# A change to a kernel

A Trainium2 kernel in raw Bass. Each change is traced through the code before it is run; then its result is given, and at the end why.

## The inputs

From the reference program:

~~~python
D_MODEL = 2048
BATCH = 1
SEQ = 1024
DEPTH = 2
CHUNK = 64
WINDOW = 128
WINDOW_CHUNKS = WINDOW // CHUNK
HEAD_DIM = 64
N_Q_HEADS = 16
N_KV_HEADS = 2
Q_PER_KV = N_Q_HEADS // N_KV_HEADS
D_ATTN = N_Q_HEADS * HEAD_DIM
D_KV = N_KV_HEADS * HEAD_DIM
D_RNN = 1024
N_RNN_BLOCKS = 16
RNN_BLOCK = D_RNN // N_RNN_BLOCKS
D_MIX = D_ATTN + D_RNN
D_IN = D_ATTN + 2 * D_KV + D_ATTN + D_RNN + D_RNN
CONV_WIDTH = 4
LRU_C = 8.0
ROPE_THETA = 10000.0
EPS = 1e-6
NEG_INF = -1e30
kernel_name = "hymba_swa_sink_rglru_hybrid"
_drawn_inputs = setup_inputs
def setup_inputs(seed: int = 0) -> dict:
    key = jax.random.key(seed)
    ks = jax.random.split(key, 16)
    f32 = jnp.float32
    x = jax.random.normal(ks[0], (BATCH, SEQ, D_MODEL), f32)
    norm_gain = 1.0 + 0.01 * jax.random.normal(ks[1], (DEPTH, D_MODEL), f32)
    w_in = jax.random.normal(ks[2], (DEPTH, D_MODEL, D_IN), f32) * D_MODEL ** -0.5
    conv_w = jax.random.normal(ks[3], (DEPTH, CONV_WIDTH, D_RNN), f32) * CONV_WIDTH ** -0.5
    conv_b = 0.01 * jax.random.normal(ks[4], (DEPTH, D_RNN), f32)
    w_rgate = jax.random.normal(ks[5], (DEPTH, N_RNN_BLOCKS, RNN_BLOCK, RNN_BLOCK), f32) * RNN_BLOCK ** -0.5
    b_rgate = 0.01 * jax.random.normal(ks[6], (DEPTH, D_RNN), f32)
    w_igate = jax.random.normal(ks[7], (DEPTH, N_RNN_BLOCKS, RNN_BLOCK, RNN_BLOCK), f32) * RNN_BLOCK ** -0.5
    b_igate = 0.01 * jax.random.normal(ks[8], (DEPTH, D_RNN), f32)
    a_c = jax.random.uniform(ks[9], (DEPTH, D_RNN), f32, minval=0.9, maxval=0.999)
    a0 = a_c ** (1.0 / LRU_C)
    lru_param = jnp.log(a0) - jnp.log1p(-a0)
    sinks = jax.random.normal(ks[10], (DEPTH, N_Q_HEADS), f32)
    w_out = jax.random.normal(ks[11], (DEPTH, D_MIX, D_MODEL), f32) * D_MIX ** -0.5
    final_gain = 1.0 + 0.01 * jax.random.normal(ks[12], (D_MODEL,), f32)
    return {"x": x, "norm_gain": norm_gain, "w_in": w_in, "conv_w": conv_w, "conv_b": conv_b,
            "w_rgate": w_rgate, "b_rgate": b_rgate, "w_igate": w_igate, "b_igate": b_igate,
            "lru_param": lru_param, "sinks": sinks, "w_out": w_out, "final_gain": final_gain}
def setup_inputs(seed=0):
    import zlib
    import numpy as np
    out = dict(_drawn_inputs(seed))
    spreads = {}
    factors = {'norm_gain': 8.0,
     'b_rgate': 8.0,
     'b_igate': 8.0,
     'sinks': 8.0,
     'final_gain': 33.621,
     'conv_b': 3.488}
    for name, (base, spread) in spreads.items():
        noise = np.random.default_rng([zlib.crc32(name.encode()), seed]).standard_normal(out[name].shape)
        drawn = base * np.exp(spread * noise) if base else spread * noise
        out[name] = __import__('jax').numpy.asarray(drawn.astype(out[name].dtype))
    for name, factor in factors.items():
        out[name] = (out[name] * factor).astype(out[name].dtype)
    return out
~~~

## The kernel

This version passes the check below. Parts that the changes do not touch are left out, as marked.

~~~python
from contextlib import ExitStack
import numpy as np
import concourse.bass as bass
from concourse import mybir
F32 = mybir.dt.float32
F32R = mybir.dt.float32r
ALU = mybir.AluOpType
ACT = mybir.ActivationFunctionType
AX_X = mybir.AxisListType.X
P = 128
DEPTH = 2
D = 2048
SEQ = 1024
TOK = 512
HALVES = SEQ // TOK
HD = 64
CH = 64
NCH = TOK // CH
KT = D // P
AT = 8
RT = 8
NKV = 2
TPK = AT // NKV
CW = 4
GW = 256
KU = 2
UPG = KT // KU
PG = 17
# ... lines 29 to 39 stand in the diff
O0 = PG * UPG
TILES = 2 * (PG + OG)
# ... lines 42 to 46 left out
X_EARLY = 8
# ... lines 48 to 51 left out
SS = (9, 2)
# ... lines 53 to 55 left out
NB = NCH * NKV
# ... lines 57 to 60 left out
XQ = 166
XS = O0 + (OG - 1) * UPG + 1
# ... lines 63 to 66 left out
C_GAIN, C_SINK, C_CW, C_CB, C_BR, C_BI, C_LAM, NPAR = 0, 16, 24, 56, 64, 72, 80, 88
def build(nc, xt, w, gates, par, fgain, cossin, ident, out):
    with ExitStack() as ctx:
        def sb(name, shape, dt=F32):
            return ctx.enter_context(nc.sbuf_tensor(name, [P, *shape], dt))
        def sem(name):
            return ctx.enter_context(nc.semaphore(name))
        operand = sb("operand", [KT, 2, TOK], F32R)
        x = sb("x", [KT, TOK])
        mixed = sb("mixed", [KT, TOK])
        q = sb("q", [AT, TOK])
        wraw = sb("wraw", [RING, KU * GW])
        wcut = sb("wcut", [RING, 2, KU * GW], F32R)
        kpad = sb("kpad", [2 * NKV, CH + TOK])
        vfeat = sb("vfeat", [CH + TOK])
        vtok = sb("vtok", [NCH, P])
        tab = sb("tab", [2, TOK])
        xcut = sb("xcut", [2, TOK], F32R)
        rstd = sb("rstd", [TOK])
# ... lines 86 to 90 left out
        xc = sb("xc", [TOK])
        sqr = sb("sqr", [2, TOK])
        mu = sb("mu", [TOK])
        acc = sb("acc", [TOK])
        gw = sb("gw", [GRING, 2, HD])
        gwcut = sb("gwcut", [2, 2, P], F32R)
# ... lines 97 to 100 left out
        pars = sb("pars", [DEPTH, NPAR])
        fg = sb("fg", [KT])
        idn = sb("idn", [P])
        ones = sb("ones", [P])
        mask = sb("mask", [CH])
        eps = sb("eps", [2])
        stat = sb("stat", [4, TPK])
# ... lines 108 to 113 stand in the diff
        ps_v = ctx.enter_context(nc.psum_tensor("ps_v", [P, TPK, CH], F32))
# ... lines 115 to 120 stand in the diff
        tab_in = sem("tab_in")
        gw_in = [sem(f"gw_in{i}") for i in range(GRING)]
        out_done = sem("out_done")
        out_done_p = sem("out_done_p")
        unit_done = sem("unit_done")
        ss_done = sem("ss_done")
# ... lines 127 to 131 left out
        w_hi = sem("w_hi")
# ... lines 133 to 135 left out
        sq_done = sem("sq_done")
        gained = sem("gained")
        early_sq = sem("early_sq")
        root_done = sem("root_done")
# ... lines 140 to 152 left out
        w_lo = sem("w_lo")
        op_lo = sem("op_lo")
# ... lines 155 to 158 left out
        rstd_done = sem("rstd_done")
# ... lines 160 to 168 left out
        scan_done = sem("scan_done")
        mixed_done = sem("mixed_done")
        out_ready = sem("out_ready")
# ... lines 172 to 180 stand in the diff
        def at_evac(h, l, t):
            return h * (DEPTH * TILES) + (l * TILES + t + 5)
        def at_op(h, l, mix, k):
            return h * (DEPTH * 2 * KT) + (l * 2 * KT + mix * KT + k + 1)
        def at_acc(h, n):
            return h * (3 * KT - X_EARLY - 2) + (n - X_EARLY)
        def at_sq(h, n):
            return h * (3 * KT - X_EARLY) + (n - X_EARLY)
        def bank_of(l, tile):
# ... lines 190 to 281 stand in the diff
                        for n, (a, b) in enumerate(((0, 0), (0, 1), (1, 0))):
                            if (kk, m, n) == (KU - 1, 1, 2) and s + 1 < SLOTS and STREAM[s + 1][1] == 0:
                                pe.wait_ge(evac, h * (DEPTH * TILES) + (l * TILES + 2 * STREAM[s + 1][0] + 2))
                            last = pe.matmul(bank[:, :], wcut[:, u % RING, a, c:c + P], operand[:, k, b, :],
                                             start=(k == 0 and n == 0), stop=(k == KT - 1 and n == 2))
# ... lines 287 to 292 stand in the diff
            def last_sum_of_squares(h):
                pe.wait_ge(acc_done, at_acc(h, KT * (DEPTH + 1) - 2))
                pe.wait_ge(pt_done, per_layer(h, DEPTH - 1, NB, NB))
                pe.matmul(ps_ss, ones[:, :], acc[:, :], start=True, stop=False)
                for k in (KT - 2, KT - 1):
                    pe.wait_ge(sq_done, at_sq(h, KT * DEPTH + k + 1))
                    last = pe.matmul(ps_ss, ones[:, :], sqr[:, k % 2, :], start=False, stop=k == KT - 1)
                last.then_inc(ss_done, 1)
# ... lines 301 to 332 left out
            def values(h, l, b):
                kv, c = b // NCH, b % NCH
                pe.wait_ge(pt_done, per_layer(h, l, NB, b + 1))
                if b > 0:
                    pe.wait_ge(attn_done, per_layer(h, l, NB, b))
# ... lines 338 to 341 left out
            def gate(h, l, j, which):
# ... lines 343 to 349 left out
                    pe.wait_ge(r_done, per_layer(h, l, RT, j + 1))
                for i, (a, b) in enumerate(((0, 0), (0, 1), (1, 0))):
# ... lines 352 to 361 stand in the diff
                            v_transposes(h, l, (s - VT_TR) // 2)
                        for b in range(NB):
# ... lines 364 to 367 left out
                        if s in S0:
                            scores(h, l, S0.index(s))
# ... lines 370 to 389 stand in the diff
                               scale=pars[:, gain, C_GAIN + k:C_GAIN + k + 1]).then_inc(op_hi, 1)
            def mixed_hi(h, l, k):
                n = GATES.index(("ga", k) if k < AT else ("gr", k - AT))
                act.wait_ge(mixed_done, per_layer(h, l, KT, n + 1))
                act.wait_ge(unit_done, at_unit(h, l, O0 - UPG + k // KU))
                act.activation(operand[:, k, 0, :], mixed[:, k, :], ACT.Copy).then_inc(op_hi, 1)
# ... lines 396 to 402 stand in the diff
                    act.wait_ge(acc_done, at_acc(h, i - 1))
                if k < 2 and n > 0:
# ... lines 405 to 416 stand in the diff
                to = gt[:, :] if k == 0 else gy[:, k % 2, :]
# ... lines 418 to 426 stand in the diff
                    act.wait_ge(k_done, per_layer(h, l, 5, 4))
                if n > 1:
                    act.wait_ge(q_done, per_layer(h, l, AT, n - 1) + 1)
                for quad in range(4):
                    src, dst = 32 * quad, 32 * (quad ^ 1)
                    act.activation(gy[dst:dst + 32, 1, :], bank_of(l, tile)[src:src + 32, :],
                                   ACT.Copy).then_inc(shift_done, 1)
            def key_cross(h, l):
                act.wait_ge(k_done, per_layer(h, l, 5, 4))
                for kv in range(NKV):
                    a, b = HD * kv, HD * (1 - kv)
                    act.activation(kpad[b:b + HD, NKV * kv + 1 - kv, :],
                                   kpad[a:a + HD, NKV * kv + kv, :], ACT.Copy).then_inc(cross_done, 1)
            def v_copy(h, l, i):
                act.wait_ge(vt_done, per_layer(h, l, 2, i + 1) + 1)
                act.activation(vtok[:, 4 * i:4 * i + 4, :], ps_t[:, :, :], ACT.Copy, scale=0.5).then_inc(vtok_done, 1)
# ... lines 443 to 447 left out
            def exponent(h, l, b):
# ... lines 449 to 452 left out
                for t in range(TPK):
                    act.activation(prob[:, t, :], ps_s[:, t, :], ACT.Exp, scale=HD ** -0.5,
                                   bias=stat[:, 1, t:t + 1], accum_out=stat[:, 3, t:t + 1]).then_inc(exp_done, 1)
# ... lines 456 to 472 left out
            def conv_hi(h, l, j):
                act.wait_ge(conv_done, per_layer(h, l, RT, j + 1))
                act.wait_ge(g_done, per_layer(h, l, 2 * RT, 2 * j) + 2 * GRING)
                act.activation(xcut[:, 0, :], xc[:, :], ACT.Copy).then_inc(xc_hi, 1)
            def rnn_r(h, l, j):
# ... lines 478 to 480 left out
                act.activation(r_in, ps_g[:, :], ACT.Tanh, scale=0.5,
                               bias=pars[:, l, C_BR + j:C_BR + j + 1]).then_inc(r_done, 1)
            def rnn_i(h, l, j):
                act.wait_ge(g_done, per_layer(h, l, 2 * RT, 2 * j + 2) + 2 * GRING)
                if j > 0:
                    act.wait_ge(scan_done, per_layer(h, l, RT, j))
                act.activation(i_in, ps_g[:, :], ACT.Tanh, scale=0.5,
# ... lines 488 to 493 stand in the diff
                act.activation(r_in, acc[:, :], ACT.Square).then_inc(a_done, 1)
# ... lines 495 to 522 stand in the diff
                        if l == 0 and s > 0 and s % 2 == 0 and X_EARLY + s <= KT:
                            for k in (X_EARLY + s - 2, X_EARLY + s - 1):
                                square(h, 0, k)
# ... lines 526 to 561 left out
                            if s == R0[j] + 6:
                                rnn_a(h, l, j)
# ... lines 564 to 588 stand in the diff
            dve.sem_inc(q_done, 1)
            dve.sem_inc(gw_lo, 2 * GRING)
            dve.memset(mask[:, :], NEG).then_inc(dve_set, 1)
            dve.memset(eps[:, :], EPS).then_inc(dve_set, 1)
# ... lines 593 to 608 stand in the diff
                dve.wait_ge(op_hi, at_op(h, l, 0, k))
                src, gain = (x if l == 1 else mixed), l % DEPTH
                dve.scalar_tensor_tensor(operand[:, k, 1, :], src[:, k, :], pars[:, gain, C_GAIN + k:C_GAIN + k + 1],
                                         operand[:, k, 0, :].bitcast(F32), ALU.mult, ALU.subtract).then_inc(op_lo, 1)
            def mixed_lo(h, l, k):
                dve.wait_ge(op_hi, at_op(h, l, 1, k))
                dve.tensor_tensor(operand[:, k, 1, :], mixed[:, k, :], operand[:, k, 0, :].bitcast(F32),
                                  ALU.subtract).then_inc(op_lo, 1)
            def add_square(h, n, k):
                i = n * KT + k
# ... lines 619 to 624 stand in the diff
                    ins = dve.tensor_copy(acc[:, :], sqr[:, 0, :])
                else:
                    dve.wait_ge(acc_done, at_acc(h, i))
                    ins = dve.tensor_tensor(acc[:, :], acc[:, :], sqr[:, k % 2, :], ALU.add)
                ins.then_inc(acc_done, 1)
            def add_early_square(h, k):
                dve.wait_ge(early_sq, h * X_EARLY + (X_EARLY + k + 1))
                if k > 1:
                    dve.wait_ge(early_acc, h * (X_EARLY - 1) + (X_EARLY - 1 + k - 1))
# ... lines 634 to 645 stand in the diff
                dve.tensor_tensor(gy[:, 1, :], gy[:, 1, :], tab[:, 1, :], ALU.mult).then_inc(evac, 1)
                dve.wait_ge(evac, at_evac(h, l, tile))
            def group_done(h, l, tile):
                dve.wait_ge(unit_done, at_unit(h, l, STREAM.index((tile // 2, UPG - 1))))
            def keys(h, l):
                group_done(h, l, EV_K)
                rope(h, l, 0, EV_K)
                dve.wait_ge(s_done, per_layer(h, l, NB, 1))
                for kv in range(NKV):
                    a = HD * kv
                    dve.tensor_copy(kpad[a:a + HD, NKV * kv + kv, 0:CH], khist[a:a + HD, l, :]).then_inc(k_done, 1)
                    dve.tensor_tensor(kpad[a:a + HD, NKV * kv + kv, CH:CH + TOK], gy[a:a + HD, 0, :],
                                      gy[a:a + HD, 1, :], ALU.add).then_inc(k_done, 1)
# ... lines 659 to 675 left out
            def gate_in(h, l, n):
                tile = tile_of(*GATES[n])
                group_done(h, l, tile)
                dve.tensor_tensor(gy[:, n % 2, :], bank_of(l, tile)[:, :], rstd[:, :], ALU.mult).then_inc(evac, 1)
            def silu(h, l, n):
                dve.wait_ge(gt_done, per_layer(h, l, KT, n + 1))
                dve.scalar_tensor_tensor(gy[:, n % 2, :], gt[:, :], 1.0, gy[:, n % 2, :],
                                         ALU.add, ALU.mult).then_inc(gate_done, 1)
            def gated(h, l, n):
                what, t = GATES[n]
                dve.wait_ge(gate_done, per_layer(h, l, KT, n + 1))
                if what == "ga":
                    dve.wait_ge(attn_done, per_layer(h, l, NB, NCH * (t // TPK + 1)))
                else:
                    dve.wait_ge(scan_done, per_layer(h, l, RT, t + 1))
                k = t if what == "ga" else AT + t
                dve.tensor_tensor(mixed[:, k, :], mixed[:, k, :], gy[:, n % 2, :], ALU.mult).then_inc(mixed_done, 1)
# ... lines 693 to 710 stand in the diff
            def conv(h, l, j):
                group_done(h, l, tile_of("xr", j))
                dve.tensor_copy(xr[:, 0:CW - 1], chist[:, l, j, :])
                dve.tensor_tensor(xr[:, CW - 1:], bank_of(l, tile_of("xr", j))[:, :], rstd[:, :], ALU.mult).then_inc(evac, 1)
                dve.wait_ge(evac, at_evac(h, l, tile_of("xr", j)))
                dve.tensor_copy(chist[:, l, j, :], xr[:, TOK:TOK + CW - 1])
            def taps(h, l, j, part):
                for c in (0, 1) if part == 0 else range(2, CW):
                    wc = pars[:, l, C_CW + CW * j + c:C_CW + CW * j + c + 1]
# ... lines 720 to 728 stand in the diff
                n = l * RT + j
                dve.wait_ge(gw_hi, h * (2 * DEPTH * RT) + (2 * n + 2))
                for a in (0, HD):
                    dve.tensor_tensor(gwcut[a:a + HD, 1, :, a:a + HD], gw[a:a + HD, n % GRING, :, :],
                                      gwcut[a:a + HD, 0, :, a:a + HD].bitcast(F32),
                                      ALU.subtract).then_inc(gw_lo, 1)
            def conv_lo(h, l, j):
                dve.wait_ge(xc_hi, per_layer(h, l, RT, j + 1))
                dve.tensor_tensor(xcut[:, 1, :], xc[:, :], xcut[:, 0, :].bitcast(F32),
                                  ALU.subtract).then_inc(xc_lo, 1)
            def lru_z(h, l, j):
                dve.wait_ge(r_done, per_layer(h, l, RT, j + 1))
# ... lines 741 to 753 stand in the diff
                dve.tensor_copy(hlast[:, l, j:j + 1], mixed[:, AT + j, TOK - 1:TOK])
            def residual(h, l, t):
                if l == 0 and t == 0:
                    dve.wait_ge(xres_in, h * 16 + 16)
                group_done(h, l, tile_of("o", t))
                dve.tensor_tensor(x[:, t, :], bank_of(l, tile_of("o", t))[:, :], x[:, t, :], ALU.add).then_inc(evac, 1)
            setup = [1]
            def then(ins):
# ... lines 762 to 767 stand in the diff
            then(dve.reciprocal(f, f))
            then(dve.tensor_tensor(f, f, e, ALU.mult))
            then(dve.tensor_tensor(f2, f, f, ALU.mult))
# ... lines 771 to 783 stand in the diff
            then(dve.tensor_scalar(decay4[:, :, :], pos, 4.0, None, ALU.mult))
            sinks = pars[:, :, C_SINK:C_SINK + AT]
            biases = pars[:, :, C_BR:C_BR + 2 * RT]
            dve.tensor_scalar(sinks, sinks, HD ** 0.5, None, ALU.mult).then_inc(dve_set, 1)
            dve.tensor_scalar(biases, biases, 0.5, None, ALU.mult).then_inc(dve_set, 1)
            dve.wait_ge(dve_set, 4)
# ... lines 790 to 808 stand in the diff
                            for t in (KT - 2, KT - 1):
                                add_square(h, 1, t)
                            for k in (KT - 2, KT - 1):
                                x_lo(h, 1, k)
# ... lines 813 to 852 left out
                            conv_lo(h, l, R0.index(s - 2))
# ... lines 854 to 862 stand in the diff
                                residual(h, l, 2 * g)
                                residual(h, l, 2 * g + 1)
# ... lines 865 to 881 stand in the diff
    d = np.arange(P) % HD
    cos = np.cos(ang)[:, d % 32].T
    sin = np.sin(ang)[:, d % 32].T * np.where(d < 32, -1.0, 1.0)[:, None]
    both = np.stack([cos, sin]).astype(np.float32)
    return np.ascontiguousarray(both.reshape(2, P, HALVES, TOK).transpose(0, 2, 1, 3))
def kernel(x, norm_gain, w_in, conv_w, conv_b, w_rgate, b_rgate, w_igate, b_igate,
# ... lines 888 to 890 left out
    def arr(a):
        return np.asarray(a)
    def tiles(a):
# ... lines 894 to 900 stand in the diff
    source = [first[GROUPS[g][0]] + GROUPS[g][1] for g, _ in STREAM]
    w = np.concatenate([wi, wo], axis=1)[:, source, [j for _, j in STREAM]]
    w = w.reshape(DEPTH, SLOTS, P, KU * GW)
    gates = np.stack([arr(w_rgate), arr(w_igate)], axis=3).reshape(DEPTH, RT, P, 2, HD)
    sink = np.repeat(arr(sinks).reshape(DEPTH, AT, 2), HD, axis=2).transpose(2, 0, 1)
    cw = tiles(conv_w).transpose(0, 1, 3, 2).reshape(P, DEPTH, RT * CW)
    par = np.concatenate([tiles(norm_gain), sink, cw, tiles(conv_b), tiles(b_rgate), tiles(b_igate),
                          tiles(lru_param)], axis=2)
    arrays = {"xt": xt, "w": w, "gates": gates, "par": par, "fgain": tiles(final_gain),
              "cossin": rope_tables(), "ident": np.eye(P, dtype=np.float32)}
# ... lines 911 to 919 left out
~~~

## The check

Each version is built for the chip and then run in the instruction-level simulator with its race detector on. The run must end, and the outputs must be finite and agree with the reference within bounds. A version can fail by a data race, a semaphore race, a deadlock, NaN or inf, wrong values, a read of memory that it has not written, or a refusal by the build. The simulator fills memory that was never written with NaN and refuses most reads of bytes that still belong to an earlier tile.

## Change 1, to the kernel above

~~~diff
--- before.py
+++ after.py
@@ -29,11 +29,15 @@
 OG = 8
 SLOTS = (PG + OG) * UPG
 UNITS = DEPTH * SLOTS
+TOTAL = HALVES * UNITS
 RING = 4
 AHEAD = RING - 1
 OUT_P = 5
-STORES = ((5, 6), (0, 1), (6, 8), (1, 3), (8, 11))
-STORES_P = ((3, 5), (11, 14), (14, 16))
+STORES = ((5, 7), (9, 11), (13, 15))
+STORES_S = ((7, 9), (11, 13), (15, 16))
+STORES_P = ((0, 3), (3, 5))
+STORES_W = ((0, 4), (4, 8), (8, 12), (12, 16))
+LAST = HALVES - 1
 GRING = 2
 EPS = 1e-6
 NEG = -1e30
@@ -108,6 +112,7 @@
         sp = sb("sp", [6, DEPTH, RT])
         decay4 = sb("decay4", [DEPTH, RT])
         r_in, i_in = sqr[:, 0, :], sqr[:, 1, :]
+        rout = mu
         proj = [ctx.enter_context(nc.psum_tensor(f"proj{i}", [P, TOK], F32)) for i in range(4)]
         ps_s = ctx.enter_context(nc.psum_tensor("ps_s", [P, TPK, P], F32))
         ps_t = ctx.enter_context(nc.psum_tensor("ps_t", [P, TPK, P], F32))
@@ -115,6 +120,7 @@
         ps_g = ctx.enter_context(nc.psum_tensor("ps_g", [P, TOK], F32))
         ps_ss = ps_t[:, :, :].rearrange("p a b -> p (a b)")
         w_in = [sem(f"w_in{i}") for i in range(RING)]
+        pars_in = sem("pars_in")
         par_in = sem("par_in")
         x_in = [sem(f"x_in{i}") for i in range(KT // 2)]
         xres_in = sem("xres_in")
@@ -172,9 +178,9 @@
         dve_set = sem("dve_set")
         step = sem("step")
         pool_set = sem("pool_set")
-        x_free = sem("x_free")
         out_pool = sem("out_pool")
-        rstd_free = sem("rstd_free")
+        rout_done = sem("rout_done")
+        out_done_s = sem("out_done_s")
         block = ctx.enter_context(nc.Block())
         def at_unit(h, l, s):
             return h * UNITS + (l * SLOTS + s + 1)
@@ -190,92 +196,87 @@
             return proj[2 * ((l * (PG + OG) + tile // 2) % 2) + tile % 2]
         def per_layer(h, l, count, n):
             return h * (DEPTH * count) + (l * count + n)
+        def x_landed(h, k):
+            return 32 * h + 16 * (k + 1) if k < 2 else 16 * (h + 1)
         @block.sync
         def _(sp_):
-            def first_load(i):
-                sp_.dma_start(mixed[:, 2 * i:2 * i + 2, :], xt[0, :, 2 * i:2 * i + 2, :]).then_inc(x_in[i], 16)
-            for dst, src in ((pars[:, :, :], par), (fg[:, :], fgain), (idn[:, :], ident)):
-                sp_.dma_start(dst, src).then_inc(par_in, 16)
-            for u in range(RING):
-                if u % 2 == 0:
-                    first_load(u // 2)
+            def x_load(h, i):
+                if i == 0:
+                    for k in range(2):
+                        sp_.dma_start(mixed[:, k, :], xt[h, :, k, :]).then_inc(x_in[0], 16)
+                else:
+                    sp_.dma_start(mixed[:, 2 * i:2 * i + 2, :], xt[h, :, 2 * i:2 * i + 2, :]).then_inc(x_in[i], 16)
+            sp_.dma_start(mixed[:, 0, :], xt[0, :, 0, :]).then_inc(x_in[0], 16)
+            sp_.dma_start(wraw[:, 0, :], w[0, 0]).then_inc(w_in[0], 16)
+            sp_.dma_start(mixed[:, 1, :], xt[0, :, 1, :]).then_inc(x_in[0], 16)
+            sp_.dma_start(wraw[:, 1, :], w[0, 1]).then_inc(w_in[1], 16)
+            x_load(0, 1)
+            for u in (2, 3):
                 sp_.dma_start(wraw[:, u, :], w[0, u]).then_inc(w_in[u], 16)
-            for i in range(RING // 2, KT // 2):
-                first_load(i)
-            with sp_.Fori(0, HALVES) as h:
+            for i in range(2, KT // 2):
+                x_load(0, i)
+            for h in range(HALVES):
                 for l in range(DEPTH):
                     for s in range(SLOTS):
-                        u = l * SLOTS + s
-                        sp_.wait_ge(w_lo, h * UNITS + (u + 1))
-                        ahead = (u + RING) % UNITS
-                        sp_.dma_start(wraw[:, u % RING, :],
-                                      w[ahead // SLOTS, ahead % SLOTS]).then_inc(w_in[u % RING], 16)
+                        u = h * UNITS + l * SLOTS + s
+                        if u + RING < TOTAL:
+                            sp_.wait_ge(w_lo, u + 1)
+                            ahead = (u + RING) % UNITS
+                            sp_.dma_start(wraw[:, u % RING, :],
+                                          w[ahead // SLOTS, ahead % SLOTS]).then_inc(w_in[u % RING], 16)
                         if l == 0 and s in (4, TAB_LD):
                             sp_.wait_ge(q_done, per_layer(h, s // TAB_LD, AT, 1))
                             sp_.dma_start(tab[:, 0, :], cossin[0, h]).then_inc(tab_in, 16)
                             sp_.dma_start(tab[:, 1, :], cossin[1, h]).then_inc(tab_in, 16)
                         if l == 0 and s == 60:
-                            sp_.wait_ge(x_free, h + 1)
+                            if h > 0:
+                                sp_.wait_ge(out_done_p, 16 * len(STORES_W) * h)
                             sp_.dma_start(x[:, :, :], xt[h]).then_inc(xres_in, 16)
                         if s + 8 in R0:
                             j = R0.index(s + 8)
                             n = l * RT + j
                             sp_.wait_ge(gw_lo, h * (2 * DEPTH * RT) + (2 * n + 2))
                             sp_.dma_start(gw[:, n % GRING, :, :], gates[l, j]).then_inc(gw_in[n % GRING], 16)
-                        if l == 1 and s == O0 + 12:
+                        if l == 1 and s == O0 + 12 and h < LAST:
                             sp_.wait_ge(op_lo, at_op(h, 1, 1, KT - 1))
                             for i in range(KT // 2):
-                                sp_.dma_start(mixed[:, 2 * i:2 * i + 2, :],
-                                              xt[h + 1, :, 2 * i:2 * i + 2, :]).then_inc(x_in[i], 16)
-            for i in range(KT // 2):
-                sp_.wait_ge(x_in[i], 16 * (HALVES + 1))
-            for i in range(RING):
-                sp_.wait_ge(w_in[i], 16 * (HALVES * UNITS // RING + 1))
+                                x_load(h + 1, i)
+            for a, b in STORES_S:
+                sp_.wait_ge(out_ready, b - OUT_P)
+                sp_.dma_start(out[LAST, :, a:b, :], x[:, a:b, :]).then_inc(out_done_s, 16)
+            sp_.wait_ge(out_done_s, 16 * len(STORES_S))
         @block.gpsimd
         def _(pool):
-            pool.sem_inc(x_free, 1)
-            pool.sem_inc(rstd_free, 1)
-            pool.memset(kpad[:, :, :], 0.0).then_inc(pool_set, 1)
+            pool.memset(gwcut[:, :, :, :].bitcast(F32), 0.0).then_inc(pool_set, 1)
+            pool.memset(ones[:, :], 1.0).then_inc(pool_set, 1)
             pool.memset(khist[:, :, :], 0.0).then_inc(pool_set, 1)
             pool.memset(vhist[:, :, :], 0.0).then_inc(pool_set, 1)
-            pool.memset(gwcut[:, :, :, :].bitcast(F32), 0.0).then_inc(pool_set, 1)
-            pool.memset(ones[:, :], 1.0).then_inc(pool_set, 1)
+            pool.memset(kpad[:, :, :], 0.0).then_inc(pool_set, 1)
             pool.wait_ge(pool_set, 5)
-            with pool.Fori(0, HALVES) as h:
-                pool.wait_ge(gained, h * OUT_P + OUT_P)
-                pool.wait_ge(rstd_done, h * 3 + 3)
-                for k in range(OUT_P):
-                    pool.tensor_tensor(x[:, k, :], x[:, k, :], rstd[:, :], ALU.mult).then_inc(out_pool, 1)
-                pool.wait_ge(out_pool, h * OUT_P + OUT_P)
-                pool.sem_inc(rstd_free, 1)
-                for a, b in STORES_P:
-                    if b > OUT_P:
-                        pool.wait_ge(out_ready, h * (KT - OUT_P) + (b - OUT_P))
+            for h in range(HALVES):
+                pool.wait_ge(rout_done, h + 1)
+                pool.wait_ge(gained, h * KT + KT)
+                for k in range(OUT_P if h == LAST else KT):
+                    pool.tensor_tensor(x[:, k, :], x[:, k, :], rout[:, :], ALU.mult).then_inc(out_pool, 1)
+                for a, b in STORES_P if h == LAST else STORES_W:
+                    pool.wait_ge(out_pool, h * KT + b)
                     pool.dma_start(out[h, :, a:b, :], x[:, a:b, :]).then_inc(out_done_p, 16)
-                pool.wait_ge(out_done, (h * 16 + 16) * len(STORES))
-                pool.wait_ge(out_done_p, (h * 16 + 16) * len(STORES_P))
-                pool.sem_inc(x_free, 1)
-            pool.wait_ge(out_done, 16 * HALVES * len(STORES))
-            pool.wait_ge(out_done_p, 16 * HALVES * len(STORES_P))
+            pool.wait_ge(out_done_p, 16 * (LAST * len(STORES_W) + len(STORES_P)))
         @block.tensor
         def _(pe):
             pe.sem_inc(s_done, 1)
             pe.sem_inc(vt_done, 1)
             pe.sem_inc(g_done, 2 * GRING)
-            pe.wait_ge(par_in, 48)
-            pe.wait_ge(pool_set, 5)
             def unit(h, l, s):
                 u = l * SLOTS + s
                 g, j = STREAM[s]
                 if s == 0:
                     pe.wait_ge(evac, h * (DEPTH * TILES) + (l * TILES + 2))
                 pe.wait_ge(w_lo, h * UNITS + (u + 1))
-                if g == 0:
-                    pe.wait_ge(op_lo, at_op(h, l, 0, KU * j + KU - 1))
-                if g == PG:
-                    pe.wait_ge(op_lo, at_op(h, l, 1, KU * j + KU - 1))
                 for kk in range(KU):
                     k = KU * j + kk
+                    if g in (0, PG):
+                        pe.wait_ge(op_lo, at_op(h, l, g // PG, k))
                     for m in range(2):
                         bank = proj[2 * ((l * (PG + OG) + g) % 2) + m]
                         c = kk * GW + m * P
@@ -287,6 +288,9 @@
                 last.then_inc(unit_done, 1)
             def sum_of_squares(h, n):
                 pe.wait_ge(acc_done, at_acc(h, KT * (n + 1)))
+                if h == 0 and n == 0:
+                    pe.wait_ge(par_in, 32)
+                    pe.wait_ge(pool_set, 5)
                 if n:
                     pe.wait_ge(pt_done, per_layer(h, n - 1, NB, NB))
                 pe.matmul(ps_ss, ones[:, :], acc[:, :], start=True, stop=True).then_inc(ss_done, 1)
@@ -352,10 +356,12 @@
                     last = pe.matmul(ps_g[:, :], gwcut[:, a, which, :], xcut[:, b, :],
                                      start=i == 0, stop=i == 2)
                 last.then_inc(g_done, 1)
-            with pe.Fori(0, HALVES) as h:
+            for h in range(HALVES):
                 for l in range(DEPTH):
                     for s in range(SLOTS):
                         unit(h, l, s)
+                        if h > 0 and l == 0 and s == 1:
+                            last_sum_of_squares(h - 1)
                         if s == SS[l]:
                             sum_of_squares(h, l)
                         if s in (VT_TR, VT_TR + 2):
@@ -370,20 +376,20 @@
                         for j in range(RT):
                             if s in (R0[j] + 3, R0[j] + 4):
                                 gate(h, l, j, s - R0[j] - 3)
-                last_sum_of_squares(h)
+            last_sum_of_squares(LAST)
         @block.scalar
         def _(act):
-            def weight_hi(h, u):
-                act.wait_ge(w_in[u % RING], h * (16 * UNITS // RING) + 16 * (u // RING + 1))
+            def weight_hi(u):
+                act.wait_ge(w_in[u % RING], 16 * (u // RING + 1))
                 if u >= RING:
-                    act.wait_ge(unit_done, h * UNITS + (u - RING + 1))
+                    act.wait_ge(unit_done, u - RING + 1)
                 act.activation(wcut[:, u % RING, 0, :], wraw[:, u % RING, :], ACT.Copy).then_inc(w_hi, 1)
             def x_hi(h, l, k):
                 if l == 1:
                     act.wait_ge(evac, at_evac(h, 0, tile_of("o", k)))
                 else:
-                    act.wait_ge(x_in[k // 2], h * 16 + (16 if l == 0 else 32))
-                if l > 0 and not isinstance(h, int):
+                    act.wait_ge(x_in[k // 2], x_landed(h + l // DEPTH, k))
+                if l > 0 and h >= 0:
                     act.wait_ge(unit_done, at_unit(h, l - 1, SLOTS - UPG + k // KU))
                 src, gain = (x if l == 1 else mixed), l % DEPTH
                 act.activation(operand[:, k, 0, :], src[:, k, :], ACT.Copy,
@@ -396,7 +402,9 @@
             def square(h, n, k):
                 i = n * KT + k
                 if n == 0:
-                    act.wait_ge(x_in[k // 2], h * 16 + 16)
+                    act.wait_ge(x_in[k // 2], x_landed(h, k))
+                    if h > 0 and k == X_EARLY:
+                        act.wait_ge(ss_done, 3 * h)
                 else:
                     act.wait_ge(evac, at_evac(h, n - 1, tile_of("o", k)))
                 if i >= X_EARLY + 2:
@@ -405,12 +413,12 @@
                     act.wait_ge(scan_done, per_layer(h, n - 1, RT, RT))
                 src = mixed if n == 0 else x
                 act.activation(sqr[:, k % 2, :], src[:, k, :], ACT.Square).then_inc(sq_done, 1)
-                if n == DEPTH and k < OUT_P:
-                    act.wait_ge(sq_done, at_sq(h, i + 1))
-                    act.activation(x[:, k, :], x[:, k, :], ACT.Copy, scale=fg[:, k:k + 1]).then_inc(gained, 1)
+            def gain(h, k):
+                act.wait_ge(sq_done, at_sq(h, DEPTH * KT + k + 1))
+                act.activation(x[:, k, :], x[:, k, :], ACT.Copy, scale=fg[:, k:k + 1]).then_inc(gained, 1)
             def early_square(h, k):
-                act.wait_ge(x_in[k // 2], h * 16 + 32)
-                if k == 0 and not isinstance(h, int):
+                act.wait_ge(x_in[k // 2], x_landed(h + 1, k))
+                if k == 0 and h >= 0:
                     act.wait_ge(mixed_done, per_layer(h, DEPTH - 1, KT, KT))
                 if k > 2:
                     act.wait_ge(early_acc, h * (X_EARLY - 1) + (X_EARLY - 1 + k - 2))
@@ -418,9 +426,10 @@
                 act.activation(to, mixed[:, k, :], ACT.Square).then_inc(early_sq, 1)
             def root(h, n):
                 act.wait_ge(ss_done, h * 3 + n + 1)
-                if n == 0:
-                    act.wait_ge(rstd_free, h + 1)
-                act.activation(rstd[:, :], ps_ss, ACT.Sqrt, scale=1.0 / D, bias=eps[:, 0:1]).then_inc(root_done, 1)
+                if n == DEPTH:
+                    act.wait_ge(scan_done, per_layer(h, 1, RT, RT))
+                to = rout if n == DEPTH else rstd
+                act.activation(to[:, :], ps_ss, ACT.Sqrt, scale=1.0 / D, bias=eps[:, 0:1]).then_inc(root_done, 1)
             def shift(h, l, n, tile):
                 act.wait_ge(unit_done, at_unit(h, l, STREAM.index((tile // 2, UPG - 1))))
                 if n == 1:
@@ -488,6 +497,8 @@
                                bias=pars[:, l, C_BI + j:C_BI + j + 1]).then_inc(i_done, 1)
             def rnn_a(h, l, j):
                 act.wait_ge(z_done, per_layer(h, l, RT, j + 1))
+                if h > 0 and l == 0 and j == 0:
+                    act.wait_ge(out_pool, h * KT)
                 act.activation(acc[:, :], r_in, ACT.Exp, scale=-1.0).then_inc(a_done, 1)
                 act.activation(mu[:, :], r_in, ACT.Tanh).then_inc(a_done, 1)
                 act.wait_ge(a_done, per_layer(h, l, 3 * RT, 3 * j + 2))
@@ -495,28 +506,43 @@
             def rnn_mult(h, l, j):
                 act.wait_ge(m2_done, per_layer(h, l, RT, j + 1))
                 act.activation(mu[:, :], mu[:, :], ACT.Sqrt, scale=0.0625).then_inc(mult_done, 1)
-            act.wait_ge(par_in, 48)
+            act.dma_start(pars[:, :, :], par).then_inc(pars_in, 16)
+            act.dma_start(idn[:, :], ident).then_inc(par_in, 16)
+            act.dma_start(fg[:, :], fgain).then_inc(par_in, 16)
+            act.wait_ge(pars_in, 16)
+            for k in (0, 1):
+                x_hi(-1, DEPTH, k)
+                weight_hi(k)
+            for k in (2, 3):
+                x_hi(-1, DEPTH, k)
+            for u in (2, 3):
+                weight_hi(u)
             lam = pars[:, :, C_LAM:C_LAM + RT]
             act.activation(sp[:, 0, :, :], lam, ACT.Abs).then_inc(act_set, 1)
             act.wait_ge(act_set, 1)
             act.activation(sp[:, 1, :, :], sp[:, 0, :, :], ACT.Exp, scale=-1.0).then_inc(abs_done, 1)
-            for u in range(RING):
-                if u % 2 == 0:
-                    for k in (u, u + 1):
-                        x_hi(-1, DEPTH, k)
-                weight_hi(0, u)
             for k in range(RING, X_EARLY):
                 x_hi(-1, DEPTH, k)
             for k in range(X_EARLY):
                 early_square(-1, k)
-            act.wait_ge(dve_set, 4)
-            with act.Fori(0, HALVES) as h:
+            act.wait_ge(pool_set, 5)
+            act.wait_ge(par_in, 32)
+            for h in range(HALVES):
                 for l in range(DEPTH):
                     for s in range(SLOTS):
-                        u = l * SLOTS + s
-                        if u > 0:
-                            weight_hi(h, u + AHEAD)
-                        act.wait_ge(w_hi, h * UNITS + (u + AHEAD + 1))
+                        u = h * UNITS + l * SLOTS + s
+                        if u > 0 and u + AHEAD < TOTAL:
+                            weight_hi(u + AHEAD)
+                            act.wait_ge(w_hi, u + AHEAD + 1)
+                        if h == 0 and l == 0 and s == SS[0]:
+                            act.wait_ge(dve_set, 4)
+                        if h > 0 and l == 0 and s == 0:
+                            for k in (KT - 2, KT - 1):
+                                square(h - 1, DEPTH, k)
+                            for k in (KT - 2, KT - 1):
+                                gain(h - 1, k)
+                        if h > 0 and l == 0 and s == 2:
+                            root(h - 1, DEPTH)
                         if l == 0 and s % 2 and X_EARLY + s < KT:
                             for k in (X_EARLY + s - 1, X_EARLY + s):
                                 x_hi(h, 0, k)
@@ -564,25 +590,27 @@
                         for k in range(KT):
                             if s == (MS + k // 2 if k < KT - 2 else MS + 10 + 2 * (k % 2)):
                                 mixed_hi(h, l, k)
-                            if s == XS + k // 2 and k < (KT - 2, X_EARLY)[l]:
+                            if s == XS + k // 2 and k < (KT - 2, X_EARLY)[l] and (l == 0 or h < LAST):
                                 x_hi(h, l + 1, k)
-                            if l == 1 and k < X_EARLY and s == XQ + 2 * k:
+                            if l == 1 and h < LAST and k < X_EARLY and s == XQ + 2 * k:
                                 early_square(h, k)
                         for g in range(OG - 1):
                             if s == O0 + UPG * (g + 1):
-                                square(h, l + 1, 2 * g)
-                                square(h, l + 1, 2 * g + 1)
-                for k in (KT - 2, KT - 1):
-                    square(h, 2, k)
-                weight_hi(h, UNITS + AHEAD)
-                root(h, 2)
-                act.activation(eps[:, 1:2], eps[:, 0:1], ACT.Copy)
-                for a, b in STORES:
-                    if b <= OUT_P:
-                        act.wait_ge(out_pool, h * OUT_P + b)
-                    else:
-                        act.wait_ge(out_ready, h * (KT - OUT_P) + (b - OUT_P))
-                    act.dma_start(out[h, :, a:b, :], x[:, a:b, :]).then_inc(out_done, 16)
+                                for k in (2 * g, 2 * g + 1):
+                                    square(h, l + 1, k)
+                                for k in (2 * g, 2 * g + 1):
+                                    if l == 1:
+                                        gain(h, k)
+            for k in (KT - 2, KT - 1):
+                square(LAST, DEPTH, k)
+            act.activation(eps[:, 1:2], eps[:, 0:1], ACT.Sqrt)
+            root(LAST, DEPTH)
+            for k in (KT - 2, KT - 1):
+                gain(LAST, k)
+            for a, b in STORES:
+                act.wait_ge(out_ready, b - OUT_P)
+                act.dma_start(out[LAST, :, a:b, :], x[:, a:b, :]).then_inc(out_done, 16)
+            act.wait_ge(out_done, 16 * len(STORES))
         @block.vector
         def _(dve):
             dve.sem_inc(evac, 4)
@@ -593,16 +621,15 @@
             dve.memset(chist[:, :, :, :], 0.0)
             dve.memset(hlast[:, :, :], 0.0).then_inc(step, 1)
             first = SETUP
-            dve.wait_ge(par_in, 48)
-            dve.wait_ge(pool_set, 5)
+            dve.wait_ge(pars_in, 16)
             dve.wait_ge(step, 1)
             count = [0]
-            def mark(ins, h):
+            def mark(ins):
                 ins.then_inc(step, 1)
                 count[0] += 1
-                dve.wait_ge(step, h * STEPS + (first + count[0]))
-            def weight_lo(h, u):
-                dve.wait_ge(w_hi, h * UNITS + (u + 1))
+                dve.wait_ge(step, first + count[0])
+            def weight_lo(u):
+                dve.wait_ge(w_hi, u + 1)
                 dve.tensor_tensor(wcut[:, u % RING, 1, :], wraw[:, u % RING, :],
                                   wcut[:, u % RING, 0, :].bitcast(F32), ALU.subtract).then_inc(w_lo, 1)
             def x_lo(h, l, k):
@@ -619,6 +646,8 @@
                 dve.wait_ge(sq_done, at_sq(h, i + 1))
                 if n == 0 and k == X_EARLY:
                     dve.wait_ge(early_acc, h * (X_EARLY - 1) + (X_EARLY - 1))
+                    if h > 0:
+                        dve.wait_ge(ss_done, 3 * h)
                     ins = dve.tensor_tensor(acc[:, :], gt[:, :], sqr[:, k % 2, :], ALU.add)
                 elif k == 0:
                     dve.wait_ge(ss_done, h * 3 + n)
@@ -634,12 +663,15 @@
                 dve.tensor_tensor(gt[:, :], gt[:, :], gy[:, k % 2, :], ALU.add).then_inc(early_acc, 1)
             def reciprocal_root(h, n):
                 dve.wait_ge(root_done, h * 3 + n + 1)
-                dve.reciprocal(rstd[:, :], rstd[:, :]).then_inc(rstd_done, 1)
-                dve.wait_ge(rstd_done, h * 3 + n + 1)
+                if n == DEPTH:
+                    dve.reciprocal(rout[:, :], rout[:, :]).then_inc(rout_done, 1)
+                else:
+                    dve.reciprocal(rstd[:, :], rstd[:, :]).then_inc(rstd_done, 1)
+                    dve.wait_ge(rstd_done, h * DEPTH + n + 1)
             def tables(h, l):
                 dve.wait_ge(tab_in, per_layer(h, l, 32, 32))
                 dve.tensor_tensor(tab[:, 0, :], tab[:, 0, :], rstd[:, :], ALU.mult)
-                mark(dve.tensor_tensor(tab[:, 1, :], tab[:, 1, :], rstd[:, :], ALU.mult), h)
+                mark(dve.tensor_tensor(tab[:, 1, :], tab[:, 1, :], rstd[:, :], ALU.mult))
             def rope(h, l, n, tile):
                 dve.tensor_tensor(gy[:, 0, :], bank_of(l, tile)[:, :], tab[:, 0, :], ALU.mult)
                 dve.wait_ge(shift_done, per_layer(h, l, 4 * (AT + 1), 4 * n + 4))
@@ -693,18 +725,18 @@
             def softmax_max(h, l, b):
                 kv, c = b // NCH, b % NCH
                 dve.wait_ge(s_done, per_layer(h, l, NB, b + 1) + 1)
-                if c == 0:
+                if c == 0 and h == 0:
                     mark(dve.tensor_tensor(ps_s[:, :, 0:CH], ps_s[:, :, 0:CH],
-                                           mask[:, :].unsqueeze(1).to_broadcast([P, TPK, CH]), ALU.add), h)
-                mark(dve.tensor_reduce(stat[:, 0, :], ps_s[:, :, :], AX_X, ALU.max), h)
+                                           mask[:, :].unsqueeze(1).to_broadcast([P, TPK, CH]), ALU.add))
+                mark(dve.tensor_reduce(stat[:, 0, :], ps_s[:, :, :], AX_X, ALU.max))
                 sink = pars[:, l, C_SINK + TPK * kv:C_SINK + TPK * kv + TPK]
-                mark(dve.tensor_tensor(stat[:, 0, :], stat[:, 0, :], sink, ALU.max), h)
-                mark(dve.tensor_tensor(stat[:, 2, :], sink, stat[:, 0, :], ALU.subtract), h)
+                mark(dve.tensor_tensor(stat[:, 0, :], stat[:, 0, :], sink, ALU.max))
+                mark(dve.tensor_tensor(stat[:, 2, :], sink, stat[:, 0, :], ALU.subtract))
                 dve.tensor_scalar(stat[:, 1, :], stat[:, 0, :], -HD ** -0.5, None, ALU.mult).then_inc(max_done, 1)
             def softmax_norm(h, l, b):
                 dve.wait_ge(exp_done, per_layer(h, l, (TPK + 1) * NB, (TPK + 1) * (b + 1)))
-                mark(dve.tensor_tensor(stat[:, 3, :], stat[:, 3, :], stat[:, 2, :], ALU.add), h)
-                mark(dve.reciprocal(stat[:, 3, :], stat[:, 3, :]), h)
+                mark(dve.tensor_tensor(stat[:, 3, :], stat[:, 3, :], stat[:, 2, :], ALU.add))
+                mark(dve.reciprocal(stat[:, 3, :], stat[:, 3, :]))
                 dve.tensor_tensor(prob[:, :, :], prob[:, :, :],
                                   stat[:, 3, :].unsqueeze(2).to_broadcast([P, TPK, P]),
                                   ALU.mult).then_inc(p_done, 1)
@@ -720,9 +752,9 @@
                     src = xr[:, c:c + TOK]
                     if c == 0:
                         mark(dve.tensor_scalar(xc[:, :], src, wc, pars[:, l, C_CB + j:C_CB + j + 1],
-                                               ALU.mult, ALU.add), h)
+                                               ALU.mult, ALU.add))
                     elif c < CW - 1:
-                        mark(dve.scalar_tensor_tensor(xc[:, :], src, wc, xc[:, :], ALU.mult, ALU.add), h)
+                        mark(dve.scalar_tensor_tensor(xc[:, :], src, wc, xc[:, :], ALU.mult, ALU.add))
                     else:
                         dve.scalar_tensor_tensor(xc[:, :], src, wc, xc[:, :], ALU.mult, ALU.add).then_inc(conv_done, 1)
             def gate_weights_lo(h, l, j):
@@ -741,13 +773,13 @@
                 dve.tensor_scalar(r_in, r_in, 1.0, decay4[:, l, j:j + 1], ALU.add, ALU.mult).then_inc(z_done, 1)
             def lru_input(h, l, j):
                 dve.wait_ge(i_done, per_layer(h, l, RT, j + 1))
-                mark(dve.scalar_tensor_tensor(i_in, i_in, 1.0, xc[:, :], ALU.add, ALU.mult), h)
+                mark(dve.scalar_tensor_tensor(i_in, i_in, 1.0, xc[:, :], ALU.add, ALU.mult))
             def lru_m2(h, l, j):
                 dve.wait_ge(a_done, per_layer(h, l, 3 * RT, 3 * j + 3))
                 dve.scalar_tensor_tensor(mu[:, :], r_in, 1.0, mu[:, :], ALU.add, ALU.mult).then_inc(m2_done, 1)
             def lru_scan(h, l, j):
                 dve.wait_ge(mult_done, per_layer(h, l, RT, j + 1))
-                mark(dve.tensor_tensor(i_in, i_in, mu[:, :], ALU.mult), h)
+                mark(dve.tensor_tensor(i_in, i_in, mu[:, :], ALU.mult))
                 dve.tensor_tensor_scan(mixed[:, AT + j, :], acc[:, :], i_in, hlast[:, l, j:j + 1],
                                        ALU.mult, ALU.add).then_inc(scan_done, 1)
                 dve.wait_ge(scan_done, per_layer(h, l, RT, j + 1))
@@ -762,6 +794,15 @@
                 ins.then_inc(step, 1)
                 setup[0] += 1
                 dve.wait_ge(step, setup[0])
+            for k in (0, 1):
+                x_lo(-1, DEPTH, k)
+                weight_lo(k)
+            for k in (2, 3):
+                x_lo(-1, DEPTH, k)
+            for u in (2, 3):
+                weight_lo(u)
+            for k in range(RING, X_EARLY):
+                x_lo(-1, DEPTH, k)
             dve.wait_ge(abs_done, 1)
             e, f, f2, poly, pos = (sp[:, n, :, :] for n in (1, 2, 3, 4, 5))
             then(dve.tensor_scalar(f, e, 2.0, None, ALU.add))
@@ -771,13 +812,6 @@
             then(dve.tensor_scalar(poly, f2, 1.0 / 17, None, ALU.mult))
             for n in (15, 13, 11, 9, 7, 5, 3):
                 then(dve.scalar_tensor_tensor(poly, poly, 1.0 / n, f2, ALU.add, ALU.mult))
-            for u in range(RING):
-                if u % 2 == 0:
-                    for k in (u, u + 1):
-                        x_lo(-1, DEPTH, k)
-                weight_lo(0, u)
-            for k in range(RING, X_EARLY):
-                x_lo(-1, DEPTH, k)
             then(dve.scalar_tensor_tensor(poly, poly, 1.0, f, ALU.add, ALU.mult))
             then(dve.tensor_scalar(pos, pars[:, :, C_LAM:C_LAM + RT], -1.0, 0.0, ALU.mult, ALU.max))
             then(dve.scalar_tensor_tensor(pos, poly, 2.0, pos, ALU.mult, ALU.add))
@@ -790,19 +824,25 @@
             assert setup[0] == SETUP
             for k in range(1, X_EARLY):
                 add_early_square(-1, k)
-            with dve.Fori(0, HALVES) as h:
+            dve.wait_ge(pool_set, 5)
+            for h in range(HALVES):
                 for l in range(DEPTH):
                     for s in range(SLOTS):
-                        u = l * SLOTS + s
-                        if u > 0:
-                            weight_lo(h, u + AHEAD)
-                        dve.wait_ge(w_lo, h * UNITS + (u + AHEAD + 1))
+                        u = h * UNITS + l * SLOTS + s
+                        if u > 0 and u + AHEAD < TOTAL:
+                            weight_lo(u + AHEAD)
+                            dve.wait_ge(w_lo, u + AHEAD + 1)
+                        if h > 0 and l == 0 and s == 0:
+                            for t in (KT - 2, KT - 1):
+                                residual(h - 1, 1, t)
                         if l == 0 and s % 2 and X_EARLY + s < KT:
                             for k in (X_EARLY + s - 1, X_EARLY + s):
                                 x_lo(h, 0, k)
                         if l == 0 and s > 0 and s % 2 == 0 and X_EARLY + s <= KT:
                             for k in (X_EARLY + s - 2, X_EARLY + s - 1):
                                 add_square(h, 0, k)
+                        if h > 0 and l == 0 and s == 3:
+                            reciprocal_root(h - 1, DEPTH)
                         if l == 1 and s == 0:
                             for t in (KT - 2, KT - 1):
                                 residual(h, 0, t)
@@ -854,9 +894,9 @@
                         for k in range(KT):
                             if s == (MS + k // 2 if k < KT - 2 else MS + 10 + 2 * (k % 2)):
                                 mixed_lo(h, l, k)
-                            if s == XS + k // 2 and k < (KT - 2, X_EARLY)[l]:
+                            if s == XS + k // 2 and k < (KT - 2, X_EARLY)[l] and (l == 0 or h < LAST):
                                 x_lo(h, l + 1, k)
-                            if l == 1 and 0 < k < X_EARLY and s == XQ + 2 * k:
+                            if l == 1 and h < LAST and 0 < k < X_EARLY and s == XQ + 2 * k:
                                 add_early_square(h, k)
                         for g in range(OG - 1):
                             if s == O0 + UPG * (g + 1):
@@ -865,17 +905,14 @@
                             if s == O0 + UPG * (g + 1) + 1:
                                 add_square(h, l + 1, 2 * g)
                                 add_square(h, l + 1, 2 * g + 1)
-                for t in (KT - 2, KT - 1):
-                    residual(h, 1, t)
-                weight_lo(h, UNITS + AHEAD)
-                reciprocal_root(h, 2)
-                for k in range(OUT_P, KT):
-                    dve.scalar_tensor_tensor(x[:, k, :], x[:, k, :], fg[:, k:k + 1], rstd[:, :],
-                                             ALU.mult, ALU.mult).then_inc(out_ready, 1)
-                mark(dve.memset(mask[:, :], 0.0), h)
-            assert count[0] == STEPS, count[0]
+            for t in (KT - 2, KT - 1):
+                residual(LAST, 1, t)
+            reciprocal_root(LAST, DEPTH)
+            dve.wait_ge(rout_done, HALVES)
+            for k in range(OUT_P, KT):
+                dve.wait_ge(gained, LAST * KT + k + 1)
+                dve.tensor_tensor(x[:, k, :], x[:, k, :], rout[:, :], ALU.mult).then_inc(out_ready, 1)
 SETUP = 17
-STEPS = DEPTH * (1 + NKV + 5 * NB + (3 + 1 + 1) * RT) + 1
 def rope_tables():
     inv = 10000.0 ** (-np.arange(0, HD, 2, dtype=np.float32) / np.float32(HD))
     ang = np.arange(SEQ, dtype=np.float32)[:, None] * inv.astype(np.float32)[None, :]
@@ -894,7 +931,6 @@
         a = arr(a)
         return np.moveaxis(a.reshape(*a.shape[:-1], -1, P), -1, 0)
     xt = arr(x)[0].T.reshape(KT, P, HALVES, TOK).transpose(2, 1, 0, 3)
-    xt = np.concatenate([xt, xt[:1]])
     wi = arr(w_in).reshape(DEPTH, UPG, KU, P, PG, GW).transpose(0, 4, 1, 3, 2, 5)
     wo = arr(w_out).reshape(DEPTH, UPG, KU, P, OG, GW).transpose(0, 4, 1, 3, 2, 5)
     first = {"q": 0, "kv": 4, "ga": 5, "xr": 9, "gr": 13, "o": PG}
~~~

### Trace

1. Hunks in order.
- Constants: `TOTAL`, `LAST`, new store lists for the SP, ACT and Pool queues.
- `rout = mu`; new `pars_in`, `rout_done`, `out_done_s`; `x_free` and `rstd_free` removed.
- `x_landed`; `x_load` splits tiles 0 and 1 into two DMAs on `x_in[0]`; the loops over h are unrolled; the reload of x waits on `out_done_p`.
- Pool: memsets reordered, and x multiplied by `rout` (16 tiles in half 0, 5 in half 1).
- PE: start waits moved, `op_lo` waited per k, the last sum of half 0 moved to half 1, s = 1.
- ACT: `weight_hi(u)` with a global u, `gain` separate, `root` into `rout`, a wait in `rnn_a`, new prologue and tail.
- DVE: global u, mask only in half 0, `rout`, prologue moved, tail.
- Host: the extra copy of `xt` removed.

2. Weight ring. UNITS = 400 and TOTAL = 800. SP loads u+4 while that is below 800, after `w_lo >= u+1`. ACT waits `w_in[u%4] >= 16*(u//4+1)`: u=0 needs 16, u=403 needs 1616 on slot 3, and slot 3 has had 101 loads by then. `weight_hi(403)` runs at u=400 and waits `unit_done >= 400`. PE's unit 399 needs `w_lo >= 400`, which was met earlier, so no cycle forms. Each slot has its own semaphore, and its next load follows `w_lo`, so one load per slot is in flight.

3. Can the move across the half boundary deadlock? DVE at h=1, s=0 runs `residual(0,1,14)` and `(0,1,15)` after the last unit of half 0. PE unit (1,0,0) first waits `evac >= 102`, which the initial 4 plus 98 tiles meet; the wait for 104 before its last matmul does need those two residuals, and they wait for no unit of half 1. ACT squares 14 and 15 after them. PE runs `last_sum_of_squares(0)` after unit s=1, ACT `root` at s=2, DVE its reciprocal at s=3. At s=2 DVE's `add_square(1,0,8)` waits `ss_done >= 3`, and that comes from PE without anything later from DVE. The chain closes.

4. Counts. `sq_done` has 8+16+16 = 40 per half and `acc_done` 8+16+14 = 38, matching `at_sq` and `at_acc`. `rstd_done` now has 2 per half, with `h * DEPTH + n + 1`. `gained` has 16 per half; Pool waits 16, then 32. `out_pool` reaches 16 in half 0, then 19 and 21 serve `h * KT + b`.

5. Does anything overwrite the last sum's operands? `sqr` is rewritten by `square(1,0,8)`, behind `act.wait_ge(ss_done, 3 * h)`; tile 9 follows on ACT. `acc` is rewritten behind the same wait on DVE. `ps_ss` is rewritten at s=9 after `acc_done` increments that DVE issues after waiting `root_done` at s=3, so ACT's read is over.

6. `rout` is `mu`. `root(h, DEPTH)` writes it after all `scan_done`, hence after the last DVE read of mu. Pool reads it for 16 tiles in half 0; the first new write in `rnn_a(1,0,0)` waits `out_pool >= 16`. Pool needs only `gained` and `rout_done`, both produced before that point. This holds.

7. x. Pool multiplies after all gains; each gain follows its own square through `sq_done`, and that square followed the residual. The reload at s=60 waits `out_done_p >= 64`, which is all four DMAs of `STORES_W`. The half 1 stores depend on later work, so they cannot help that wait. In the tail the ranges 0-3, 3-5, 5-7, 7-9, 9-11, 11-13, 13-15 and 15-16 cover every tile once.

8. Operand reuse: `x_hi(1,0,8)` has no `unit_done` wait of its own. ACT has first run `square(0,2,14)` and `(0,2,15)`, which wait on `evac` of the last residual group and so on all units of half 0.

9. Start-up. `pars_in >= 16` has one DMA; `par_in >= 32` covers both of its DMAs. PE reads `ones` after `pool_set >= 5`; ACT waits it before the loop, and DVE too. `eps` is first needed at the root of s=10, and `dve_set >= 4` stands before it, at s=9. `abs_done` is signalled by ACT without waiting on DVE, and DVE's `x_lo` of tiles 4 to 7 needs only ACT. Setup marks still start from `step` 1. No cycle here. The `v_transposes` slot is set in unprinted lines, so its position relative to s=9 is not judged.

10. Does each `x_in` wait name one DMA? For i ≥ 1 there is one DMA per half and `16 * (h + 1)`. For i = 0 SP issues `mixed[:, 0, :]` and `mixed[:, 1, :]`, both `.then_inc(x_in[0], 16)`, with only the issue of a weight load between them and no wait. ACT's first read is `x_hi(-1, DEPTH, 0)`: `x_landed(0, 0)` = 16, so it waits `x_in[0] >= 16` while the total in flight is 32.

11. Could the same queue make 16 mean the first DMA? The Trainium skill (DMA: Bandwidth & Descriptors) says that a DMA's engines finish independently, that completion is not FIFO per issuing engine, and that two in-flight DMAs sharing a semaphore can satisfy the first's threshold with increments of the second. With 128 partitions each has 16 engine increments: 12 from tile 0 and 4 from tile 1 make 16 while four engines' shares of tile 0 are outstanding. Nothing orders the second issue behind the first's completion or behind ACT's wait.

12. The reload repeats it: `x_load(1, 0)` issues both, and `x_landed(1, 0)` = 48 lies between 32 and 64. `early_square(0, 0)` and `x_hi(0, 2, 0)` use that threshold. The removed form had one two-tile DMA per semaphore and waited for its full total. `tab_in` and `par_in` also share, yet wait for the sum of all issued; `x_in[0]` alone has an intermediate threshold.

13. Ranking. Values would probably be right if completions happen to come in issue order, so wrong values or NaN are less likely than a report on the semaphore. The same place could also be reported as a data race on `mixed[:, 0, :]`, but the direct fault is a wait at 16 that either DMA's increments can meet. The boundary handoffs, rings, stores and `rout` all closed. The forecast is a semaphore race on `x_in[0]` at the first load; the remaining doubt is whether the detector takes DMAs of one queue as ordered.

Verdict before the run: it fails with a semaphore race (chance of passing: 35 in 100).

### Result

The version failed with a semaphore race.

~~~text
SemaphoreRace: Activation (I-14045) waits for semaphore $106 x_in0 >= 16, which can be met by SP (I-52) (incremented it to 16) and also by SP (I-54) (incremented it to 32): on hardware the wait may pass after either.
~~~

## Trying a fix

Steps 10 to 12 found this fault: SP's I-52 and I-54, likely the loads of tiles 0 and 1, both raise `x_in0` ($106), and Activation's I-14045 waits for 16. Tile 1 needs its own semaphore, in the reload too; that keeps the split loads.

~~~diff
--- before.py
+++ after.py
@@ -123,5 +123,5 @@
         pars_in = sem("pars_in")
         par_in = sem("par_in")
-        x_in = [sem(f"x_in{i}") for i in range(KT // 2)]
+        x_in = [sem(f"x_in{i}") for i in range(KT // 2 + 1)]
         xres_in = sem("xres_in")
         tab_in = sem("tab_in")
@@ -198,5 +198,5 @@
             return h * (DEPTH * count) + (l * count + n)
         def x_landed(h, k):
-            return 32 * h + 16 * (k + 1) if k < 2 else 16 * (h + 1)
+            return x_in[KT // 2 if k == 1 else k // 2], 16 * (h + 1)
         @block.sync
         def _(sp_):
@@ -204,10 +204,10 @@
                 if i == 0:
                     for k in range(2):
-                        sp_.dma_start(mixed[:, k, :], xt[h, :, k, :]).then_inc(x_in[0], 16)
+                        sp_.dma_start(mixed[:, k, :], xt[h, :, k, :]).then_inc(x_in[k * (KT // 2)], 16)
                 else:
                     sp_.dma_start(mixed[:, 2 * i:2 * i + 2, :], xt[h, :, 2 * i:2 * i + 2, :]).then_inc(x_in[i], 16)
             sp_.dma_start(mixed[:, 0, :], xt[0, :, 0, :]).then_inc(x_in[0], 16)
             sp_.dma_start(wraw[:, 0, :], w[0, 0]).then_inc(w_in[0], 16)
-            sp_.dma_start(mixed[:, 1, :], xt[0, :, 1, :]).then_inc(x_in[0], 16)
+            sp_.dma_start(mixed[:, 1, :], xt[0, :, 1, :]).then_inc(x_in[KT // 2], 16)
             sp_.dma_start(wraw[:, 1, :], w[0, 1]).then_inc(w_in[1], 16)
             x_load(0, 1)
@@ -389,5 +389,5 @@
                     act.wait_ge(evac, at_evac(h, 0, tile_of("o", k)))
                 else:
-                    act.wait_ge(x_in[k // 2], x_landed(h + l // DEPTH, k))
+                    act.wait_ge(*x_landed(h + l // DEPTH, k))
                 if l > 0 and h >= 0:
                     act.wait_ge(unit_done, at_unit(h, l - 1, SLOTS - UPG + k // KU))
@@ -403,5 +403,5 @@
                 i = n * KT + k
                 if n == 0:
-                    act.wait_ge(x_in[k // 2], x_landed(h, k))
+                    act.wait_ge(*x_landed(h, k))
                     if h > 0 and k == X_EARLY:
                         act.wait_ge(ss_done, 3 * h)
@@ -418,5 +418,5 @@
                 act.activation(x[:, k, :], x[:, k, :], ACT.Copy, scale=fg[:, k:k + 1]).then_inc(gained, 1)
             def early_square(h, k):
-                act.wait_ge(x_in[k // 2], x_landed(h + 1, k))
+                act.wait_ge(*x_landed(h + 1, k))
                 if k == 0 and h >= 0:
                     act.wait_ge(mixed_done, per_layer(h, DEPTH - 1, KT, KT))
~~~

Each `x_in` semaphore now has one DMA per half, and each threshold is its full total, 16 then 32. The reload is issued behind `op_lo`, after the waits for 16. All three printed wait sites take the pair from `x_landed`. One more semaphore is used; the left-out declarations hide the total, but it should fit. The main risk is a second fault in the moved half boundary or the reused `mu`, which the trace found closed. Chance of passing: 77 in 100.

The patched version passed the check.

The run confirms that no wait on `x_in` can now be met by another load, and that the build accepts one more semaphore, which the forecast had to guess because declarations are left out; the patched version was not run on a chip. This cures the fault. The split loads, their early issue and the waits per tile all stay, and no order is added. The same run covers first load and reload, neither tested alone.

## Why change 1 failed

The DMA page of the Trainium skill gives the rule: a DMA's engines finish independently, so increments of a second DMA in flight can fill a count meant for the first. An increment that a `>=` wait does not count is safe when it is ordered after the wait or after the increments counted; here it was neither. Before change 1, one two-tile DMA per half on `x_in[0]`, awaited in full, protected these lines. On a chip stale parts of tile 0 are possible.

The trace in hindsight. The forecast was right. Steps 10 and 11 decided it, and step 12 found the same flaw in the reload. The numbers recount: 1616 is 16*101 for u=403, 102 is 4+98, 40 and 38 are the counts per half, and `x_landed(1, 0)` = 48 lies between 32 and 64. The result settles the doubt of step 13 for these two loads: the checker does not take their increments of `x_in[0]` as ordered, although both are issued from SP. The pass of the patched version also agrees, in the simulator, with the closings of steps 2 to 9. Step 9 left the slot of `v_transposes` open, since its lines are left out; the run passes with it.

To carry over. When two DMAs raise the same semaphore, as after one DMA is split, check every wait for a threshold below the total of all increments that may be in flight; issue from one queue does not make the lower threshold mean the first DMA.
